# Encoder layer with gated convolution, chunk attention, memory attention and feed-forward

A Trainium2 kernel in Tile, and a series of changes to it. Each change is traced through the code, then its result is given.

Each weight block is a job: `load` brings it into a `wraw` tile by a DMA on the sync queue, `split` makes a float32r high part and a low part, and PE multiplies these with equally split activations, leaving out only the low-by-low product. `run_jobs` keeps loads three jobs ahead and splits two jobs ahead, and after each job it takes entries from `side`, which holds normalization, convolution and attention work. Activations live in 14 slots of tag "A", and PSUM is shared by four "mm" and four "sd" tiles. Tracked reads and writes order the engines, a tile waits at its first write until a slot of its tag has been released, and `after` keeps accumulation groups that share a bank in order.

## The reference

~~~python
import math
import jax, jax.numpy as jnp
from jax import lax
import numpy as np
D_MODEL = 2048
BATCH = 1
SEQ = 256
DEPTH = 1
CHUNK = 64
N_MEM = 256
N_BRANCH = 3
D_CONV = D_MODEL // 2
CONV_WIDTH = 31
ATTN_HEAD_DIM = 64
D_ATTN = D_MODEL // 2
N_ATTN_HEADS = D_ATTN // ATTN_HEAD_DIM
LEFT_CHUNKS = 8
BAND = LEFT_CHUNKS + 1
MAX_REL = 256
N_MEM_HEADS = 4
D_MEM = D_MODEL // 2
MEM_HEAD_DIM = D_MEM // N_MEM_HEADS
D_FF = ((8 * D_MODEL // 3 + 255) // 256) * 256
FFN_CONV_WIDTH = 3
D_IN = 2 * D_CONV + 3 * D_ATTN + D_MEM + N_BRANCH * D_MODEL
SPLITS = (2 * D_CONV, 2 * D_CONV + 3 * D_ATTN, 2 * D_CONV + 3 * D_ATTN + D_MEM)
EPS = 1e-6
NEG_INF = -1e30
kernel_name = 'hybrid_gated_conv_chunkattn_mem_encoder'
def rmsnorm(x, g):
    xf = x.astype(jnp.float32)
    y = xf * lax.rsqrt(jnp.mean(xf * xf, axis=-1, keepdims=True) + EPS)
    return (y * g.astype(jnp.float32)).astype(x.dtype)
def layernorm(x, g, b):
    xf = x.astype(jnp.float32)
    mu = jnp.mean(xf, axis=-1, keepdims=True)
    var = jnp.mean(jnp.square(xf - mu), axis=-1, keepdims=True)
    y = (xf - mu) * lax.rsqrt(var + EPS)
    return (y * g.astype(jnp.float32) + b.astype(jnp.float32)).astype(x.dtype)
def causal_dwconv(x, w, b):
    width = w.shape[0]
    ch = x.shape[-1]
    y = lax.conv_general_dilated(
        x, w[:, None, :].astype(x.dtype), window_strides=(1,),
        padding=[(width - 1, 0)], dimension_numbers=('NWC', 'WIO', 'NWC'),
        feature_group_count=ch)
    return y + b.astype(x.dtype)
def conv_module(u, conv_w, conv_b, ln_g, ln_b):
    a, gt = jnp.split(u, 2, axis=-1)
    h = a * jax.nn.sigmoid(gt)
    h = causal_dwconv(h, conv_w, conv_b)
    return jax.nn.silu(layernorm(h, ln_g, ln_b))
def chunk_attention(q, k, v, rel_bias):
    b, s, h, hd = q.shape
    nc = s // CHUNK
    qc = q.reshape(b, nc, CHUNK, h, hd)
    pad = ((0, 0), (LEFT_CHUNKS, 0), (0, 0), (0, 0), (0, 0))
    kp = jnp.pad(k.reshape(b, nc, CHUNK, h, hd), pad)
    vp = jnp.pad(v.reshape(b, nc, CHUNK, h, hd), pad)
    band_idx = jnp.arange(nc)[:, None] + jnp.arange(BAND)[None, :]
    kb = kp[:, band_idx].reshape(b, nc, BAND * CHUNK, h, hd)
    vb = vp[:, band_idx].reshape(b, nc, BAND * CHUNK, h, hd)
    scores = jnp.einsum('bcqhd,bckhd->bhcqk', qc, kb).astype(jnp.float32) * (hd ** -0.5)
    qi = jnp.arange(CHUNK)[:, None]
    km = jnp.arange(BAND * CHUNK)[None, :]
    dist = LEFT_CHUNKS * CHUNK + qi - km
    rel_idx = jnp.clip(dist, -MAX_REL, MAX_REL) + MAX_REL
    bias = rel_bias.astype(jnp.float32)[:, rel_idx]
    valid = jnp.repeat(band_idx >= LEFT_CHUNKS, CHUNK, axis=1)
    scores = scores + bias[None, :, None, :, :]
    scores = jnp.where(valid[None, None, :, None, :], scores, NEG_INF)
    p = jax.nn.softmax(scores, axis=-1).astype(v.dtype)
    out = jnp.einsum('bhcqk,bckhd->bcqhd', p, vb)
    return out.reshape(b, s, h * hd)
def memory_attention(q, km, vm):
    b, s, h, hd = q.shape
    scores = jnp.einsum('bshd,bmhd->bhsm', q, km).astype(jnp.float32) * (hd ** -0.5)
    p = jax.nn.softmax(scores, axis=-1).astype(vm.dtype)
    out = jnp.einsum('bhsm,bmhd->bshd', p, vm)
    return out.reshape(b, s, h * hd)
def setup_inputs(seed: int = 0) -> dict:
    key = jax.random.key(seed)
    ks = jax.random.split(key, 24)
    def nrm(k, shape, scale):
        return jax.random.normal(k, shape, jnp.float32) * scale
    def gain(k, shape):
        return 1.0 + 0.05 * jax.random.normal(k, shape, jnp.float32)
    L = DEPTH
    return {
        'x': nrm(ks[0], (BATCH, SEQ, D_MODEL), 1.0),
        'mem': nrm(ks[1], (BATCH, N_MEM, D_MODEL), 1.0),
        'mix_norm_g': gain(ks[2], (L, D_MODEL)),
        'mem_norm_g': gain(ks[3], (L, D_MODEL)),
        'w_in': nrm(ks[4], (L, D_MODEL, D_IN), D_MODEL ** -0.5),
        'gate_b': nrm(ks[5], (L, N_BRANCH * D_MODEL), 0.1),
        'conv_w': nrm(ks[6], (L, CONV_WIDTH, D_CONV), CONV_WIDTH ** -0.5),
        'conv_b': nrm(ks[7], (L, D_CONV), 0.02),
        'conv_ln_g': gain(ks[8], (L, D_CONV)),
        'conv_ln_b': nrm(ks[9], (L, D_CONV), 0.02),
        'w_conv_out': nrm(ks[10], (L, D_CONV, D_MODEL), D_CONV ** -0.5),
        'rel_bias': nrm(ks[11], (L, N_ATTN_HEADS, 2 * MAX_REL + 1), 0.1),
        'w_attn_out': nrm(ks[12], (L, D_ATTN, D_MODEL), D_ATTN ** -0.5),
        'w_mem_kv': nrm(ks[13], (L, D_MODEL, 2 * D_MEM), D_MODEL ** -0.5),
        'w_mem_out': nrm(ks[14], (L, D_MEM, D_MODEL), D_MEM ** -0.5),
        'w_o': nrm(ks[15], (L, D_MODEL, D_MODEL), D_MODEL ** -0.5),
        'ffn_norm_g': gain(ks[16], (L, D_MODEL)),
        'w_up': nrm(ks[17], (L, D_MODEL, 2 * D_FF), D_MODEL ** -0.5),
        'ffn_conv_w': nrm(ks[18], (L, FFN_CONV_WIDTH, 2 * D_FF), FFN_CONV_WIDTH ** -0.5),
        'ffn_conv_b': nrm(ks[19], (L, 2 * D_FF), 0.02),
        'w_down': nrm(ks[20], (L, D_FF, D_MODEL), D_FF ** -0.5),
        'final_norm_g': gain(ks[21], (D_MODEL,)),
    }
def reference(x, mem, mix_norm_g, mem_norm_g, w_in, gate_b, conv_w, conv_b, conv_ln_g, conv_ln_b,
              w_conv_out, rel_bias, w_attn_out, w_mem_kv, w_mem_out, w_o, ffn_norm_g, w_up,
              ffn_conv_w, ffn_conv_b, w_down, final_norm_g):
    b, s, d = x.shape
    h = x
    for l in range(DEPTH):
        xn = rmsnorm(h, mix_norm_g[l])
        proj = xn @ w_in[l]
        u_conv, qkv, q_mem, gates = jnp.split(proj, SPLITS, axis=-1)
        y_conv = conv_module(u_conv, conv_w[l], conv_b[l], conv_ln_g[l], conv_ln_b[l]) @ w_conv_out[l]
        q, k, v = jnp.split(qkv.reshape(b, s, 3, N_ATTN_HEADS, ATTN_HEAD_DIM), 3, axis=2)
        y_attn = chunk_attention(q[:, :, 0], k[:, :, 0], v[:, :, 0], rel_bias[l]) @ w_attn_out[l]
        mn = rmsnorm(mem, mem_norm_g[l])
        kv = (mn @ w_mem_kv[l]).reshape(b, mem.shape[1], 2, N_MEM_HEADS, MEM_HEAD_DIM)
        qm = q_mem.reshape(b, s, N_MEM_HEADS, MEM_HEAD_DIM)
        y_mem = memory_attention(qm, kv[:, :, 0], kv[:, :, 1]) @ w_mem_out[l]
        g = jax.nn.sigmoid(gates + gate_b[l]).reshape(b, s, N_BRANCH, d)
        merged = g[:, :, 0] * y_conv + g[:, :, 1] * y_attn + g[:, :, 2] * y_mem
        h = h + merged @ w_o[l]
        hn = rmsnorm(h, ffn_norm_g[l])
        up = causal_dwconv(hn @ w_up[l], ffn_conv_w[l], ffn_conv_b[l])
        val, gt = jnp.split(up, 2, axis=-1)
        h = h + (jax.nn.silu(gt) * val) @ w_down[l]
    return rmsnorm(h, final_norm_g)
_drawn_inputs = setup_inputs
def setup_inputs(seed=0):
    import zlib
    import numpy as np
    out = dict(_drawn_inputs(seed))
    spreads = {}
    factors = {'mem_norm_g': 8.0,
     'gate_b': 3.985,
     'conv_b': 3.682,
     'conv_ln_g': 10.957,
     'conv_ln_b': 28.165,
     'rel_bias': 25.822,
     'ffn_conv_b': 12.656,
     'ffn_norm_g': 5.098}
    for name, (base, spread) in spreads.items():
        noise = np.random.default_rng([zlib.crc32(name.encode()), seed]).standard_normal(out[name].shape)
        drawn = base * np.exp(spread * noise) if base else spread * noise
        out[name] = __import__('jax').numpy.asarray(drawn.astype(out[name].dtype))
    for name, factor in factors.items():
        out[name] = (out[name] * factor).astype(out[name].dtype)
    return out
~~~

## The kernel

This version passes the check below.

~~~python
from collections import deque
from contextlib import ExitStack
import concourse.bass as bass
import concourse.tile as tile
from concourse import mybir
from concourse.masks import make_identity
F32 = mybir.dt.float32
F32R = mybir.dt.float32r
AF = mybir.ActivationFunctionType
ALU = mybir.AluOpType
AX = mybir.AxisListType
PSUM = bass.MemoryType.PSUM
P = 128
D = 2048
T = 256
KT = D // P
DB = D // 2
BT = DB // P
D_FF = 5632
FT = D_FF // P
NH = 16
CW = 31
EPS = 1e-6
NEG = -1e30
_PAR = [("mem_g", KT), ("mix_g", KT), ("gate_b", 3 * KT), ("conv_w", BT * CW), ("conv_b", BT), ("ln_g", BT),
        ("ln_b", BT), ("ffn_g", KT), ("fin_g", KT), ("ffn_w", 2 * FT * 3), ("ffn_b", 2 * FT)]
PAR, _n = {}, 0
for _k, _c in _PAR:
    PAR[_k] = _n
    _n += _c
NPAR = _n
THIRDS = [(0, 16), (16, 16), (32, 12)]
def build(ctx, tc, d, out):
    nc = tc.nc
    const = ctx.enter_context(tc.tile_pool(name="const", bufs=1))
    wp = ctx.enter_context(tc.tile_pool(name="wp", bufs=3))
    ap_ = ctx.enter_context(tc.tile_pool(name="acts", bufs=14))
    sm = ctx.enter_context(tc.tile_pool(name="small", bufs=2))
    ps = ctx.enter_context(tc.tile_pool(name="ps", bufs=4, space=PSUM))
    def big(name, dtype=F32):
        return ap_.tile([P, 8, T], dtype, name=name, tag="A")
    def t2(name, shape=(P, 2, T)):
        return sm.tile(list(shape), F32, name=name, tag="t2", bufs=8)
    def t1(name, shape=(P, T)):
        return sm.tile(list(shape), F32, name=name, tag="t1", bufs=4)
    def t3(name):
        return sm.tile([P, 768], F32, name=name, tag="t3", bufs=5)
    def main_ps(name, shape=(P, 2, T)):
        return ps.tile(list(shape), F32, name=name, tag="mm", bufs=4)
    def side_ps(name, shape):
        return ps.tile(list(shape), F32, name=name, tag="sd", bufs=4)
    par = const.tile([P, NPAR], F32, name="par")
    ones = const.tile([P, P], F32, name="ones")
    onesb = const.tile([P, P], F32, name="onesb")
    ident = const.tile([P, P], F32, name="ident")
    def pc(name, i=0):
        c = PAR[name] + i
        return par[:, c:c + 1]
    def kt(pair, k):
        return pair[k // 8][:, k % 8, :]
    def after(ins, prev):
        if prev is not None:
            tc.add_manual_dep(ins.ins, prev.ins.name,
                              mybir.DependencyInfo(mybir.DependencyClass.NoSync, mybir.DependencyReason.DATA),
                              reason="psum group order")
    def group(prev, mms):
        last = None
        for i, (o, l, r) in enumerate(mms):
            last = nc.tensor.matmul(o, l, r, start=(i == 0), stop=(i == len(mms) - 1))
            if i == 0:
                after(last, prev)
        return last
    def split(src, hi, lo):
        nc.scalar.activation(hi, src, AF.Copy)
        nc.vector.tensor_tensor(out=lo, in0=src, in1=hi.bitcast(F32), op=ALU.subtract)
    jobs = []
    side = deque()
    LOADS, SPLITS = 3, 2
    def job(src, use, budget=1):
        jobs.append([src, use, budget, None, None])
    def load(j, pieces=1):
        n = j[0].shape[1]
        j[3] = wp.tile([P, n], F32, name="wraw", tag="raw", bufs=3)
        for i in range(pieces):
            sl = slice(i * n // pieces, (i + 1) * n // pieces)
            nc.sync.dma_start(j[3][:, sl], j[0][:, sl])
    def split_w(j, pieces=1):
        n = j[0].shape[1]
        hi = wp.tile([P, n], F32R, name="whi", tag="hi", bufs=3)
        lo = wp.tile([P, n], F32R, name="wlo", tag="lo", bufs=2)
        for i in range(pieces):
            sl = slice(i * n // pieces, (i + 1) * n // pieces)
            split(j[3][:, sl], hi[:, sl], lo[:, sl])
        j[4] = (hi, lo)
    state = {"loaded": 0, "split": 0, "run": 0}
    def advance(upto_load, upto_split):
        while state["loaded"] < min(upto_load, len(jobs)):
            load(jobs[state["loaded"]])
            state["loaded"] += 1
        while state["split"] < min(upto_split, len(jobs)):
            split_w(jobs[state["split"]])
            state["split"] += 1
    def run_jobs(n):
        for _ in range(n):
            i = state["run"]
            advance(i + 1 + LOADS, i + 1 + SPLITS)
            j = jobs[i]
            j[1](*j[4])
            j[4] = j[3] = None
            state["run"] += 1
            for _ in range(j[2]):
                if side:
                    side.popleft()()
    def drain():
        while side:
            side.popleft()()
    def ws_mms(o, hi, lo, xh, xl, nk, base=0, col=0, stride=P):
        h = [hi[:, base + k * stride + col:base + k * stride + col + P] for k in range(nk)]
        l = [lo[:, base + k * stride + col:base + k * stride + col + P] for k in range(nk)]
        mms = []
        for k in range(nk):
            mms += [(o, h[k], kt(xh, k)), (o, h[k], kt(xl, k))]
        return mms + [(o, l[k], kt(xh, k)) for k in range(nk)]
    def ws_pair(srcs, xh, xl, nk, evac, budget=1):
        st = {}
        def use(i):
            def f(hi, lo):
                if i == 0:
                    st["o"] = main_ps("mm_ps")
                    st["last"] = None
                st["last"] = group(st["last"], ws_mms(st["o"][:, i, :], hi, lo, xh, xl, nk))
                if i == 1:
                    evac(st["o"])
            return f
        for i in (0, 1):
            job(srcs[i], use(i), budget)
    def xs_group(srcs, xh, xl, evac, budget=1):
        st = {}
        def use(g):
            def f(hi, lo):
                if g == 0:
                    st["o"] = [main_ps("mm_ps", (P, 512)) for _ in range(2)]
                w3 = [(hi[:, k * 512:(k + 1) * 512], lo[:, k * 512:(k + 1) * 512]) for k in range(4)]
                for t in range(2):
                    ts = slice(t * P, (t + 1) * P)
                    mms = []
                    for k in range(4):
                        a, b = kt(xh, g * 4 + k)[:, ts], kt(xl, g * 4 + k)[:, ts]
                        mms += [(a, w3[k][0]), (b, w3[k][0])]
                    for k in range(4):
                        mms.append((kt(xh, g * 4 + k)[:, ts], w3[k][1]))
                    for i, (a, w) in enumerate(mms):
                        nc.tensor.matmul(st["o"][t], a, w, start=(g == 0 and i == 0),
                                         stop=(g == 3 and i == len(mms) - 1))
                if g == 3:
                    evac(st["o"])
            return f
        for g in range(4):
            job(srcs[g], use(g), budget)
    def newton(v, name, shape=(P, T)):
        r = sm.tile(list(shape), F32, name=name, tag=name, bufs=1)
        t = t1("nt", shape)
        nc.scalar.activation(t, v, AF.Sqrt)
        nc.vector.reciprocal(out=r, in_=t)
        t = t1("nt", shape)
        nc.vector.tensor_tensor(out=t, in0=r, in1=r, op=ALU.mult)
        nc.vector.tensor_tensor(out=t, in0=t, in1=v, op=ALU.mult)
        nc.vector.tensor_scalar(t, t, -0.5, 1.5, op0=ALU.mult, op1=ALU.add)
        nc.vector.tensor_tensor(out=r, in0=r, in1=t, op=ALU.mult)
        return r
    def rstd_bc(ssum, name, w=None):
        o = side_ps("st_ps", (P, T))
        nc.tensor.matmul(o, ones if w is None else w, ssum, start=True, stop=True)
        v = t1("nv")
        nc.vector.tensor_scalar(v, o, EPS, None, op0=ALU.add)
        return newton(v, name)
    def sum_squares(tiles, n, name):
        acc = t2(name)
        for i in range(n):
            if i == 0:
                nc.scalar.activation(acc, tiles(i), AF.Square)
                continue
            s = t2("sq")
            nc.scalar.activation(s, tiles(i), AF.Square)
            nc.vector.tensor_tensor(out=acc, in0=acc, in1=s, op=ALU.add)
        o = t1(name + "f")
        nc.vector.tensor_tensor(out=o, in0=acc[:, 0, :], in1=acc[:, 1, :], op=ALU.add)
        return o
    def pair2(tiles):
        return lambda i: tiles[i // 4][:, (i % 4) * 2:(i % 4) * 2 + 2, :]
    memr = [big("memr") for _ in range(2)]
    nc.scalar.dma_start(par[:, 0:2 * KT], d["par"][:, 0:2 * KT])
    for i in range(2):
        for q in range(2):
            nc.scalar.dma_start(memr[i][:, q * 4:q * 4 + 4, :], d["memT"][:, i * 8 + q * 4:i * 8 + q * 4 + 4, :])
    nc.scalar.dma_start(par[:, 2 * KT:], d["par"][:, 2 * KT:])
    nc.gpsimd.memset(ones, 1.0 / D)
    nc.gpsimd.memset(onesb, 1.0 / DB)
    make_identity(nc, ident)
    mh = [big("mh", F32R) for _ in range(2)]
    ml = [big("ml", F32R) for _ in range(2)]
    kmT = big("kmT")
    vm = ap_.tile([P, 2, DB], F32, name="vm", tag="A")
    xh = [None, None]
    xl = [None, None]
    S = {}
    def km_evac(m):
        def f(o):
            nc.vector.tensor_tensor(out=kmT[:, m:m + 2, :], in0=o,
                                    in1=S["mem_r"][:, None, :].broadcast_to([P, 2, T]), op=ALU.mult)
        return f
    for m in range(0, BT, 2):
        ws_pair([d["w_mk"][m], d["w_mk"][m + 1]], mh, ml, KT, km_evac(m))
    def vm_evac(g):
        def f(o):
            for t in range(2):
                nc.scalar.activation(vm[:, t, g * 512:(g + 1) * 512], o[t], AF.Copy, scale=S["mem_rt"][:, t:t + 1])
        return f
    for g in range(2):
        xs_group([d["w_mv"][g, q] for q in range(4)], mh, ml, vm_evac(g))
    load(jobs[0], 4)
    state["loaded"] = 1
    advance(3, 0)
    def mem_split(k):
        nc.scalar.activation(kt(mh, k), kt(memr, k), AF.Copy, scale=pc("mem_g", k))
        nc.vector.scalar_tensor_tensor(out=kt(ml, k), in0=kt(memr, k), scalar=pc("mem_g", k),
                                       in1=kt(mh, k).bitcast(F32), op0=ALU.mult, op1=ALU.subtract)
    hi0 = wp.tile([P, KT * P], F32R, name="whi", tag="hi", bufs=3)
    lo0 = wp.tile([P, KT * P], F32R, name="wlo", tag="lo", bufs=2)
    for q in range(4):
        sl = slice(q * 4 * P, (q + 1) * 4 * P)
        split(jobs[0][3][:, sl], hi0[:, sl], lo0[:, sl])
        for k in range(q * 4, q * 4 + 4):
            mem_split(k)
    jobs[0][4] = (hi0, lo0)
    state["split"] = 1
    advance(3, 2)
    def mem_stats():
        ssum = sum_squares(pair2(memr), 8, "ss")
        S["mem_r"] = rstd_bc(ssum, "rstd")
        o = side_ps("st_ps", (P, 2))
        nc.tensor.matmul(o[:, 0:1], ssum[:, 0:P], ones[:, 0:1], start=True, stop=True)
        nc.tensor.matmul(o[:, 1:2], ssum[:, P:T], ones[:, 0:1], start=True, stop=True)
        v = t1("nv", (P, 2))
        nc.vector.tensor_scalar(v, o, EPS, None, op0=ALU.add)
        S["mem_rt"] = newton(v, "rstdt", (P, 2))
    mem_stats()
    def x_load():
        xr = [big("xr") for _ in range(2)]
        S["xr"] = xr
        for i in range(2):
            nc.sync.dma_start(xr[i], d["xT"][:, i * 8:i * 8 + 8, :])
    def x_stats():
        ssum = sum_squares(pair2(S["xr"]), 8, "ss")
        S["x_r"] = rstd_bc(ssum, "rstdx")
    def x_norm(i):
        def f():
            if xh[i] is None:
                xh[i], xl[i] = big("xh", F32R), big("xl", F32R)
            for k in range(8):
                v = S["xr"][i][:, k, :]
                nc.vector.scalar_tensor_tensor(out=v, in0=v, scalar=pc("mix_g", i * 8 + k), in1=S["x_r"],
                                               op0=ALU.mult, op1=ALU.mult)
            for k in range(0, 8, 4):
                split(S["xr"][i][:, k:k + 4, :], xh[i][:, k:k + 4, :], xl[i][:, k:k + 4, :])
        return f
    side.extend([x_load, x_stats, x_norm(0), x_norm(1)])
    n_mem = len(jobs)
    run_jobs(n_mem - LOADS)
    drain()
    S.pop("xr")
    qmT = big("qmT")
    def qm_evac(m):
        def f(o):
            nc.scalar.activation(qmT[:, m:m + 2, :], o, AF.Copy, scale=1.0 / 16.0)
        return f
    for m in range(0, BT, 2):
        ws_pair([d["w_qm"][m], d["w_qm"][m + 1]], xh, xl, KT, qm_evac(m))
    run_jobs(len(jobs) - LOADS - state["run"])
    del mh, ml, memr
    mah = big("mah", F32R)
    mal = big("mal", F32R)
    def softmax_parts(s, mx, parts, rs):
        for i, sl in enumerate(parts):
            nc.scalar.activation(s[:, sl], s[:, sl], AF.Exp, bias=mx[:, i:i + 1], accum_out=rs[:, i:i + 1])
    def mem_head(h, qmT, kmT, vm):
        st = {}
        def a():
            o = side_ps("sd_ps", (P, 2, T))
            last = None
            for t in range(2):
                last = group(last, [(o[:, t, :], qmT[:, 2 * h + k, t * P:(t + 1) * P], kmT[:, 2 * h + k, :])
                                    for k in range(2)])
            mx = t1("mx", (P, 2))
            nc.vector.tensor_reduce(out=mx, in_=o, axis=AX.X, op=ALU.max, negate=True)
            p = t2("mp")
            rs = t1("rs", (P, 2))
            for t in range(2):
                nc.scalar.activation(p[:, t, :], o[:, t, :], AF.Exp, bias=mx[:, t:t + 1], accum_out=rs[:, t:t + 1])
            ri = t1("ri", (P, 2))
            nc.vector.reciprocal(out=ri, in_=rs)
            for t in range(2):
                nc.vector.tensor_scalar(p[:, t, :], p[:, t, :], ri[:, t:t + 1], None, op0=ALU.mult)
            st["p"] = p
        def b():
            p = st["p"]
            o = side_ps("sd_ps", (P, 2, T))
            for m in range(2):
                for t in range(2):
                    nc.tensor.transpose(o[:, m, t * P:(t + 1) * P], p[:, t, m * P:(m + 1) * P], ident)
            pt = t2("mpt")
            nc.scalar.activation(pt, o, AF.Copy)
            o = side_ps("sd_ps", (P, 2, T))
            last = None
            for f in range(2):
                c = (2 * h + f) * P
                last = group(last, [(o[:, f, :], vm[:, m, c:c + P], pt[:, m, :]) for m in range(2)])
            split(o, mah[:, 2 * h:2 * h + 2, :], mal[:, 2 * h:2 * h + 2, :])
        return [a, b]
    for h in range(4):
        side.extend(mem_head(h, qmT, kmT, vm))
    ch = big("ch")
    ca = big("ca")
    def conv_taps(i, s0, s1):
        def f():
            for s in range(s0, s1):
                w = pc("conv_w", i * CW + CW - 1 - s)
                if s == 0:
                    nc.vector.tensor_scalar(ca[:, i, :], ch[:, i, :], w, pc("conv_b", i), op0=ALU.mult, op1=ALU.add)
                else:
                    nc.vector.scalar_tensor_tensor(out=ca[:, i, s:], in0=ch[:, i, :T - s], scalar=w,
                                                   in1=ca[:, i, s:], op0=ALU.mult, op1=ALU.add)
        return f
    def u_evac(i):
        def f(o):
            g = t1("sg")
            nc.scalar.activation(g, o[:, 1, :], AF.Sigmoid)
            nc.vector.tensor_tensor(out=ch[:, i, :], in0=o[:, 0, :], in1=g, op=ALU.mult)
            for s in range(0, CW, 8):
                side.append(conv_taps(i, s, min(s + 8, CW)))
        return f
    for i in range(BT):
        ws_pair([d["w_u"][i], d["w_u"][BT + i]], xh, xl, KT, u_evac(i))
    run_jobs(len(jobs) - LOADS - state["run"])
    qT = big("qT")
    kT = big("kT")
    vt = ap_.tile([P, 2, DB], F32, name="vt", tag="A")
    def rev(a):
        dims = [list(x) for x in a.ap]
        assert dims[-1] == [1, T]
        return bass.AP(a.tensor, a.offset + P - 1, dims[:-1] + [[P, 2], [-1, P]])
    def q_evac(m):
        def f(o):
            for i in range(2):
                nc.scalar.activation(qT[:, m + i, :].rearrange("p (a b) -> p a b", a=2), rev(o[:, i, :]),
                                     AF.Copy, scale=0.125)
        return f
    def k_evac(m):
        def f(o):
            nc.scalar.activation(kT[:, m:m + 2, :], o, AF.Copy)
        return f
    def v_evac(g):
        def f(o):
            for t in range(2):
                nc.scalar.activation(vt[:, t, g * 512:(g + 1) * 512], o[t], AF.Copy)
        return f
    ah = al = None
    def layer_norm():
        st = {}
        def total(src, w):
            a = t2("ta", (P, 2, T))
            b = t2("tb", (P, 2, T))
            nc.vector.tensor_tensor(out=a, in0=src[:, 0:2, :], in1=src[:, 2:4, :], op=ALU.add)
            nc.vector.tensor_tensor(out=b, in0=src[:, 4:6, :], in1=src[:, 6:8, :], op=ALU.add)
            nc.vector.tensor_tensor(out=a, in0=a, in1=b, op=ALU.add)
            o = t1("to")
            nc.vector.tensor_tensor(out=o, in0=a[:, 0, :], in1=a[:, 1, :], op=ALU.add)
            return o
        def mean():
            s = total(ca, onesb)
            o = side_ps("st_ps", (P, T))
            nc.tensor.matmul(o, onesb, s, start=True, stop=True)
            nc.vector.tensor_tensor(out=ca, in0=ca, in1=o[:, None, :].broadcast_to([P, 8, T]), op=ALU.subtract)
            nc.scalar.activation(ch, ca, AF.Square)
        def var():
            s = total(ch, onesb)
            r = rstd_bc(s, "rstdx", onesb)
            nc.vector.tensor_tensor(out=ca, in0=ca, in1=r[:, None, :].broadcast_to([P, 8, T]), op=ALU.mult)
        def act():
            for i in range(BT):
                nc.scalar.activation(ch[:, i, :], ca[:, i, :], AF.Silu, bias=pc("ln_b", i), scale=pc("ln_g", i))
        def out_(i):
            def f():
                split(ch[:, i:i + 4, :], S["cvh"][:, i:i + 4, :], S["cvl"][:, i:i + 4, :])
            return f
        return [mean, var, act, out_(0), out_(4)]
    for m in range(0, BT, 2):
        ws_pair([d["w_q"][m], d["w_q"][m + 1]], xh, xl, KT, q_evac(m))
    for m in range(0, BT, 2):
        ws_pair([d["w_k"][m], d["w_k"][m + 1]], xh, xl, KT, k_evac(m))
    for g in range(2):
        xs_group([d["w_v"][g, q] for q in range(4)], xh, xl, v_evac(g))
    run_jobs(LOADS)
    S["cvh"], S["cvl"] = big("cvh", F32R), big("cvl", F32R)
    side.extend(layer_norm())
    run_jobs(16)
    ath = big("ath", F32R)
    atl = big("atl", F32R)
    rb = d["rev_bias"]
    NB = 2 * T + 1
    def chunk_pair(i):
        st = {}
        def a():
            bias = t3("bias").rearrange("p (h k) -> p h k", h=2)
            nc.sync.dma_start(bias[:, :, 0:P],
                              bass.AP(rb.tensor, rb.offset + 2 * i * NB + 129, [[1, P], [NB, 2], [1, P]]))
            nc.sync.dma_start(bias[:, :, P:],
                              bass.AP(rb.tensor, rb.offset + 2 * i * NB + 1, [[1, P], [NB, 2], [1, T]]))
            s = t3("sc").rearrange("p (h k) -> p h k", h=2)
            for h in range(2):
                r = slice(64 * h, 64 * h + 64)
                o = side_ps("sd_ps", (P, P + T))
                nc.tensor.matmul(o[:, 0:P], qT[r, i, 0:P], kT[r, i, 0:P], start=True, stop=True)
                nc.tensor.matmul(o[:, P:], qT[r, i, P:T], kT[r, i, :], start=True, stop=True)
                nc.vector.tensor_tensor(out=s[:, h, :], in0=o, in1=bias[:, h, :], op=ALU.add)
            s0, s1 = s[:, :, 0:P], s[:, :, P:]
            nc.gpsimd.memset(s0[64:P, :, 64:P], NEG)
            nc.gpsimd.memset(s1[64:P, :, 192:T], NEG)
            mx = t1("mx", (P, 4))
            nc.vector.tensor_reduce(out=mx[:, 0:2], in_=s0, axis=AX.X, op=ALU.max, negate=True)
            nc.vector.tensor_reduce(out=mx[:, 2:4], in_=s1, axis=AX.X, op=ALU.max, negate=True)
            rs = t1("rs", (P, 4))
            parts = [s0[:, 0, :], s0[:, 1, :], s1[:, 0, :], s1[:, 1, :]]
            for j, q in enumerate(parts):
                nc.scalar.activation(q, q, AF.Exp, bias=mx[:, j:j + 1], accum_out=rs[:, j:j + 1])
            ri = t1("ri", (P, 4))
            nc.vector.reciprocal(out=ri, in_=rs)
            for j, q in enumerate(parts):
                nc.vector.tensor_scalar(q, q, ri[:, j:j + 1], None, op0=ALU.mult)
            st["s0"], st["s1"] = s0, s1
        def b():
            s0, s1 = st["s0"], st["s1"]
            o0 = side_ps("sd_ps", (P, 2, 2, P))
            for h in range(2):
                nc.tensor.transpose(o0[:, h, 0, :], s0[:, h, :], ident)
                nc.tensor.transpose(o0[:, h, 1, :], s1[:, h, 0:P], ident)
            o1 = side_ps("sd_ps", (P, 2, P))
            for h in range(2):
                nc.tensor.transpose(o1[:, h, :], s1[:, h, P:T], ident)
            pt = t3("pt")
            nc.scalar.activation(pt[:, 0:512].rearrange("p (h t q) -> p h t q", h=2, t=2), o0, AF.Copy)
            nc.scalar.activation(pt[:, 512:768].rearrange("p (h q) -> p h q", h=2), o1, AF.Copy)
            o = side_ps("sd_ps", (P, T))
            last = None
            for h in range(2):
                c = (2 * i + h) * 64
                r = slice(64 * h, 64 * h + 64)
                m = nc.tensor.matmul(o[r, :], vt[:, 0, c:c + 64], pt[:, h * 256:h * 256 + 256], start=True, stop=False)
                after(m, last)
                last = nc.tensor.matmul(o[r, P:T], vt[:, 1, c:c + 64], pt[:, 512 + h * P:512 + h * P + P],
                                        start=False, stop=True)
            hi, lo = ath[:, i, :].rearrange("p (a b) -> p a b", a=2), atl[:, i, :].rearrange("p (a b) -> p a b", a=2)
            split(rev(o), hi, lo)
        return [a, b]
    mgh = [None, None]
    mgl = [None, None]
    branches = [(0, "w_yc", None), (2, "w_ym", None), (1, "w_ya", None)]
    outs = {0: ([S["cvh"]], [S["cvl"]]), 1: ([ath], [atl]), 2: ([mah], [mal])}
    def gate_pair(pr):
        sig = {}
        st = {}
        def g_use(b):
            def evac(o):
                s = t2("sig")
                for i in range(2):
                    nc.scalar.activation(s[:, i, :], o[:, i, :], AF.Sigmoid, bias=pc("gate_b", b * KT + 2 * pr + i))
                sig[b] = s
            return evac
        def y_use(b, n):
            def f(hi, lo):
                o = main_ps("mm_ps")
                last = None
                for i in range(2):
                    last = group(last, ws_mms(o[:, i, :], hi, lo, outs[b][0], outs[b][1], 8, base=i * 8 * P))
                if n == 0:
                    st["m"] = t2("mrg")
                    nc.vector.tensor_tensor(out=st["m"], in0=o, in1=sig[b], op=ALU.mult)
                    return
                nc.vector.tensor_tensor(out=sig[b], in0=o, in1=sig[b], op=ALU.mult)
                nc.vector.tensor_tensor(out=st["m"], in0=st["m"], in1=sig[b], op=ALU.add)
                if n == 2:
                    q, k = pr // 4, 2 * (pr % 4)
                    if mgh[q] is None:
                        mgh[q], mgl[q] = big("mgh", F32R), big("mgl", F32R)
                    split(st["m"], mgh[q][:, k:k + 2, :], mgl[q][:, k:k + 2, :])
            return f
        gs = [lambda b=b: ws_pair([d["w_g"][b * KT + 2 * pr], d["w_g"][b * KT + 2 * pr + 1]], xh, xl, KT, g_use(b))
              for b, _, _ in branches]
        ys = [lambda b=b, w=w, n=n: job(d[w][pr], y_use(b, n)) for n, (b, w, _) in enumerate(branches)]
        return gs, ys
    pairs = [gate_pair(pr) for pr in range(8)]
    for g in pairs[0][0] + pairs[1][0][:0] + pairs[0][1]:
        g()
    for pr in range(1, 8):
        for g in pairs[pr][0] + pairs[pr][1]:
            g()
    run_jobs(8)
    for i in range(8):
        side.extend(chunk_pair(i))
    for _ in range(6):
        run_jobs(1)
        for _ in range(2):
            if side:
                side.popleft()()
    drain()
    run_jobs(len(jobs) - LOADS - state["run"])
    h = [big("h") for _ in range(2)]
    for i in range(2):
        nc.sync.dma_start(h[i], d["xT"][:, i * 8:i * 8 + 8, :])
    hgh = [None, None]
    hgl = [None, None]
    acc = {}
    def pr2(tiles, m):
        return tiles[m // 8][:, m % 8:m % 8 + 2, :]
    def add_square(src, key):
        if key not in acc:
            acc[key] = sm.tile([P, 2, T], F32, name="ssacc", tag="ssacc", bufs=1)
            nc.scalar.activation(acc[key], src, AF.Square)
            return
        s = t2("sq")
        nc.scalar.activation(s, src, AF.Square)
        nc.vector.tensor_tensor(out=acc[key], in0=acc[key], in1=s, op=ALU.add)
    def fold(key):
        o = t1("ssf")
        nc.vector.tensor_tensor(out=o, in0=acc[key][:, 0, :], in1=acc[key][:, 1, :], op=ALU.add)
        return o
    def o_evac(m):
        def f(o):
            if hgh[m // 8] is None:
                hgh[m // 8], hgl[m // 8] = big("hgh", F32R), big("hgl", F32R)
            hv = pr2(h, m)
            nc.vector.tensor_tensor(out=hv, in0=o, in1=hv, op=ALU.add)
            for i in range(2):
                k = m + i
                nc.scalar.activation(kt(hgh, k), kt(h, k), AF.Copy, scale=pc("ffn_g", k))
                nc.vector.scalar_tensor_tensor(out=kt(hgl, k), in0=kt(h, k), scalar=pc("ffn_g", k),
                                               in1=kt(hgh, k).bitcast(F32), op0=ALU.mult, op1=ALU.subtract)
            add_square(hv, "ffn")
            if m == KT - 2:
                S["ffn_r"] = rstd_bc(fold("ffn"), "rstd")
        return f
    for m in range(0, KT, 2):
        ws_pair([d["w_o"][m], d["w_o"][m + 1]], mgh, mgl, KT, o_evac(m))
    def ffn_third(n):
        k0, nk = THIRDS[n]
        fh = [None, None]
        fl = [None, None]
        def up_evac(j):
            def f(o):
                q, k = (j - k0) // 8, (j - k0) % 8
                if fh[q] is None:
                    fh[q], fl[q] = big("fh", F32R), big("fl", F32R)
                u = t2("u")
                nc.vector.tensor_tensor(out=u, in0=o, in1=S["ffn_r"][:, None, :].broadcast_to([P, 2, T]), op=ALU.mult)
                c = t2("c")
                for i, tl in enumerate((j, FT + j)):
                    w = [pc("ffn_w", tl * 3 + s) for s in range(3)]
                    nc.scalar.activation(c[:, i, :], u[:, i, :], AF.Identity, scale=w[2], bias=pc("ffn_b", tl))
                    for s in (1, 2):
                        nc.vector.scalar_tensor_tensor(out=c[:, i, s:], in0=u[:, i, :T - s], scalar=w[2 - s],
                                                       in1=c[:, i, s:], op0=ALU.mult, op1=ALU.add)
                g = t1("sg")
                nc.scalar.activation(g, c[:, 1, :], AF.Silu)
                nc.vector.tensor_tensor(out=g, in0=g, in1=c[:, 0, :], op=ALU.mult)
                split(g, fh[q][:, k, :], fl[q][:, k, :])
            return f
        def down_evac(m):
            def f(o):
                hv = pr2(h, m)
                nc.vector.tensor_tensor(out=hv, in0=o, in1=hv, op=ALU.add)
                if n == 2:
                    add_square(hv, "fin")
                    for i in range(2):
                        nc.scalar.activation(kt(h, m + i), kt(h, m + i), AF.Copy, scale=pc("fin_g", m + i))
            return f
        for j in range(k0, k0 + nk):
            ws_pair([d["w_up"][j], d["w_up"][FT + j]], hgh, hgl, KT, up_evac(j))
        w = d["w_da"][n] if n < 2 else d["w_db"]
        for m in range(0, KT, 2):
            ws_pair([w[m], w[m + 1]], fh, fl, nk, down_evac(m))
    for n in range(3):
        ffn_third(n)
        run_jobs(len(jobs) - LOADS - state["run"] if n < 2 else len(jobs) - state["run"])
    acc.pop("ffn")
    r = rstd_bc(fold("fin"), "rstd")
    for m in range(0, KT, 4):
        hv = h[m // 8][:, m % 8:m % 8 + 4, :]
        nc.vector.tensor_tensor(out=hv, in0=hv, in1=r[:, None, :].broadcast_to([P, 4, T]), op=ALU.mult)
        nc.sync.dma_start(out[:, m:m + 4, :], hv)
def kernel(x, mem, mix_norm_g, mem_norm_g, w_in, gate_b, conv_w, conv_b, conv_ln_g, conv_ln_b,
           w_conv_out, rel_bias, w_attn_out, w_mem_kv, w_mem_out, w_o, ffn_norm_g, w_up,
           ffn_conv_w, ffn_conv_b, w_down, final_norm_g):
    import numpy as np
    import concourse.bacc as bacc
    from concourse.bass_utils import run_bass_kernel_spmd
    c = np.ascontiguousarray
    def act(a):
        return c(np.asarray(a)[0].T.reshape(KT, P, T).transpose(1, 0, 2))
    def cols(a):
        return np.asarray(a).reshape(-1, P).T
    def taps(a):
        a = np.asarray(a)
        return a.reshape(a.shape[0], -1, P).transpose(2, 1, 0).reshape(P, -1)
    def ws(w):
        k, n = w.shape
        return c(w.reshape(k // P, P, n // P, P).transpose(2, 1, 0, 3)).reshape(n // P, P, k)
    def xs(w):
        return c(w.reshape(4, 4, P, 2, 512).transpose(3, 0, 2, 1, 4)).reshape(2, 4, P, 2048)
    def yw(w):
        w = np.asarray(w)[0]
        return c(w.reshape(8, P, 8, 2, P).transpose(2, 1, 3, 0, 4)).reshape(8, P, 2048)
    wi = np.asarray(w_in)[0]
    wkv = np.asarray(w_mem_kv)[0]
    wd = np.asarray(w_down)[0]
    arrays = {
        "par": c(np.concatenate([cols(mem_norm_g), cols(mix_norm_g), cols(gate_b), taps(np.asarray(conv_w)[0]),
                                 cols(conv_b), cols(conv_ln_g), cols(conv_ln_b), cols(ffn_norm_g), cols(final_norm_g),
                                 taps(np.asarray(ffn_conv_w)[0]), cols(ffn_conv_b)], axis=1)),
        "memT": act(mem), "xT": act(x),
        "w_mk": ws(wkv[:, :DB]), "w_mv": xs(wkv[:, DB:]),
        "w_u": ws(wi[:, :2 * DB]), "w_q": ws(wi[:, 2 * DB:3 * DB]), "w_k": ws(wi[:, 3 * DB:4 * DB]),
        "w_v": xs(wi[:, 4 * DB:5 * DB]), "w_qm": ws(wi[:, 5 * DB:6 * DB]), "w_g": ws(wi[:, 6 * DB:]),
        "w_yc": yw(w_conv_out), "w_ya": yw(w_attn_out), "w_ym": yw(w_mem_out),
        "rev_bias": c(np.asarray(rel_bias)[0][:, ::-1]),
        "w_o": ws(np.asarray(w_o)[0]), "w_up": ws(np.asarray(w_up)[0]),
        "w_da": np.stack([ws(wd[:2048]), ws(wd[2048:4096])]), "w_db": ws(wd[4096:]),
    }
    nc = bacc.Bacc("TRN2", target_bir_lowering=False, num_devices=1, dynamic_dma_scratch_size=1024)
    ins, feeds = {}, {}
    for name, a in arrays.items():
        ins[name] = nc.dram_tensor(f"in_{name}_dram", a.shape, F32, kind="ExternalInput").ap()
        feeds[f"in_{name}_dram"] = a
    out = nc.dram_tensor("out_0_dram", (P, KT, T), F32, kind="ExternalOutput").ap()
    with tile.TileContext(nc) as tc, ExitStack() as ctx:
        build(ctx, tc, ins, out)
    r = run_bass_kernel_spmd(nc, [feeds], core_ids=[0])
    o = r.results[0]["out_0_dram"]
    return c(o.transpose(2, 1, 0)).reshape(1, T, D)
~~~

## The check

Each version is built for the chip and then run in the instruction-level simulator with its race detector on. The run must end, and the outputs must be finite and agree with the reference within bounds. A version can fail by a data race (a PSUM bank conflict among them), a semaphore race, a deadlock, NaN or inf, wrong values, a read of memory that it has not written, or a refusal by the build. The simulator fills memory that was never written with NaN and refuses most reads of bytes that still belong to an earlier tile. Tile gives a tile its slot at its first write; tiles of one tag take their slots in the order in which the code first writes them, while other ready work may be reordered; a deadlock over slots is found when the kernel is built.

## Change 1, to the kernel above

~~~diff
--- before.py
+++ after.py
@@ -245,11 +245,11 @@
         nc.vector.tensor_scalar(v, o, EPS, None, op0=ALU.add)
         S["mem_rt"] = newton(v, "rstdt", (P, 2))
     mem_stats()
-    def x_load():
-        xr = [big("xr") for _ in range(2)]
-        S["xr"] = xr
-        for i in range(2):
-            nc.sync.dma_start(xr[i], d["xT"][:, i * 8:i * 8 + 8, :])
+    S["xr"] = [big("xr") for _ in range(2)]
+    def x_load(k):
+        def f():
+            nc.sync.dma_start(S["xr"][k // 8][:, k % 8:k % 8 + 4, :], d["xT"][:, k:k + 4, :])
+        return f
     def x_stats():
         ssum = sum_squares(pair2(S["xr"]), 8, "ss")
         S["x_r"] = rstd_bc(ssum, "rstdx")
@@ -264,7 +264,7 @@
             for k in range(0, 8, 4):
                 split(S["xr"][i][:, k:k + 4, :], xh[i][:, k:k + 4, :], xl[i][:, k:k + 4, :])
         return f
-    side.extend([x_load, x_stats, x_norm(0), x_norm(1)])
+    side.extend([lambda: None] * 3 + [x_load(k) for k in range(0, KT, 4)] + [x_stats, x_norm(0), x_norm(1)])
     n_mem = len(jobs)
     run_jobs(n_mem - LOADS)
     drain()
~~~

The change creates the `xr` tiles ahead of the side queue and replaces the single `x_load` with four half-tile loads queued behind three empty entries. Two things are to be checked: whether the four loads write all of both `xr` tiles before `x_stats` and `x_norm` read them, and whether the "A" slots can be granted in the resulting order of first writes without a circular wait.

`x_load(k)` is queued for k = 0, 4, 8 and 12, each closure with its own `k`. The four DMAs write chunks 0:4 and 4:8 of `xr[0]`, then 0:4 and 4:8 of `xr[1]`, which is all 16 chunks. `x_stats`, `x_norm(0)` and `x_norm(1)` stand behind them in `side`, and their reads of `S["xr"]` are tracked against those DMAs, so they wait for the data. The queue has 3 + 4 + 3 = 10 entries. `run_jobs(n_mem - LOADS)` runs 16 - 3 = 13 jobs and takes one entry after each, so all ten are emitted before any job reads `xh` or `xl`.

Counting jobs from 0, tag "A" is first written by two `memr`, four `mh` and `ml`, `kmT` in job 1, `xr[0]` after job 3, `xr[1]` after job 5, two `xh` and two `xl` after jobs 8 and 9, and `vm` in job 11. That is 14 tiles for `bufs=14`, so none waits. The fifteenth, `qmT`, can take a slot of `memr`, whose last readers are `mem_split` and `mem_stats`, emitted ahead of every job, and from there on the first writes come in the order of the passing kernel.

Verdict: it passes the check.

Result: the version passed the check.

## Change 2, to the kernel above

~~~diff
--- before.py
+++ after.py
@@ -50,6 +50,7 @@
     def side_ps(name, shape):
         return ps.tile(list(shape), F32, name=name, tag="sd", bufs=4)
     par = const.tile([P, NPAR], F32, name="par")
+    memg = const.tile([P, KT], F32, name="memg")
     ones = const.tile([P, P], F32, name="ones")
     onesb = const.tile([P, P], F32, name="onesb")
     ident = const.tile([P, P], F32, name="ident")
@@ -78,10 +79,12 @@
     LOADS, SPLITS = 3, 2
     def job(src, use, budget=1):
         jobs.append([src, use, budget, None, None])
-    def load(j, pieces=1):
+    def load(j, pieces=1, between=None):
         n = j[0].shape[1]
-        j[3] = wp.tile([P, n], F32, name="wraw", tag="raw", bufs=3)
+        j[3] = wp.tile([P, n], F32, name="wraw", tag="raw", bufs=2)
         for i in range(pieces):
+            if between:
+                between(i)
             sl = slice(i * n // pieces, (i + 1) * n // pieces)
             nc.sync.dma_start(j[3][:, sl], j[0][:, sl])
     def split_w(j, pieces=1):
~~~

The change lowers the `raw` weight buffers from three to two, declares a `const` tile `memg`, and gives `load` an optional `between` callback. Two things are to be checked: whether each `wraw` load issued ahead under `LOADS` can get its slot from splits that come later in the code, and whether `memg` and `between` leave every existing read and call of `load` unaffected.

`load(jobs[0], 4)` and `advance(3, 0)` emit three `wraw` loads for two slots, before any split. Job 2's load waits for job 0's slot, which the four `split(jobs[0][3][:, sl], hi0[:, sl], lo0[:, sl])` calls release. They read job 0's data, write unused `whi` and `wlo` slots, and need nothing from job 2, so this wait ends.

In `run_jobs`, turn i loads job i+3 while the slots hold jobs i+1 and i+2, so the load waits for the split of job i+1. That split was emitted earlier, for job 1 by `advance(3, 2)`. It needs the `wlo` slot of job i-1, released by matmuls on job i-1's own split weights. Each of these slot waits leads to a lower job number, so no circle can close.

`memg` appears only in its declaration, and a slot is given at a first write; `mem_split` reads `pc("mem_g", k)` from `par`. Both calls, `load(jobs[0], 4)` and `load(jobs[state["loaded"]])`, leave `between` at None, so `if between:` is skipped and every DMA is issued.

Verdict: it passes the check.

Result: the version passed the check.

## Change 3, to the kernel above

~~~diff
--- before.py
+++ after.py
@@ -411,19 +411,24 @@
     def chunk_pair(i):
         st = {}
         def a():
-            bias = t3("bias").rearrange("p (h k) -> p h k", h=2)
-            nc.sync.dma_start(bias[:, :, 0:P],
+            bias = t3("bias")
+            nc.sync.dma_start(bias[:, 0:256].rearrange("p (h k) -> p h k", h=2),
                               bass.AP(rb.tensor, rb.offset + 2 * i * NB + 129, [[1, P], [NB, 2], [1, P]]))
-            nc.sync.dma_start(bias[:, :, P:],
+            nc.sync.dma_start(bias[:, 256:768].rearrange("p (h k) -> p h k", h=2),
                               bass.AP(rb.tensor, rb.offset + 2 * i * NB + 1, [[1, P], [NB, 2], [1, T]]))
-            s = t3("sc").rearrange("p (h k) -> p h k", h=2)
+            s = t3("sc")
+            o0 = side_ps("sd_ps", (P, 2, P))
+            o1 = side_ps("sd_ps", (P, 2, T))
             for h in range(2):
                 r = slice(64 * h, 64 * h + 64)
-                o = side_ps("sd_ps", (P, P + T))
-                nc.tensor.matmul(o[:, 0:P], qT[r, i, 0:P], kT[r, i, 0:P], start=True, stop=True)
-                nc.tensor.matmul(o[:, P:], qT[r, i, P:T], kT[r, i, :], start=True, stop=True)
-                nc.vector.tensor_tensor(out=s[:, h, :], in0=o, in1=bias[:, h, :], op=ALU.add)
-            s0, s1 = s[:, :, 0:P], s[:, :, P:]
+                nc.tensor.matmul(o0[:, h, :], qT[r, i, 0:P], kT[r, i, 0:P], start=True, stop=True)
+            for h in range(2):
+                r = slice(64 * h, 64 * h + 64)
+                nc.tensor.matmul(o1[:, h, :], qT[r, i, P:T], kT[r, i, :], start=True, stop=True)
+            s0 = s[:, 0:256].rearrange("p (h k) -> p h k", h=2)
+            s1 = s[:, 256:768].rearrange("p (h k) -> p h k", h=2)
+            nc.vector.tensor_tensor(out=s0, in0=o0, in1=bias[:, 0:256].rearrange("p (h k) -> p h k", h=2), op=ALU.add)
+            nc.vector.tensor_tensor(out=s1, in0=o1, in1=bias[:, 256:768].rearrange("p (h k) -> p h k", h=2), op=ALU.add)
             nc.gpsimd.memset(s0[64:P, :, 64:P], NEG)
             nc.gpsimd.memset(s1[64:P, :, 192:T], NEG)
             mx = t1("mx", (P, 4))
~~~

The change lays out `bias` and `sc` by query block instead of by head and gathers both heads' scores in two PSUM tiles, `o0` and `o1`. Two things are to be checked: whether the `s0` and `s1` views match the bias columns, masks and reads in `b`, and whether both heads' `start=True` matmuls can share a bank with every score intact when the vector adds read it.

`bias` and `s` both cut 768 columns at 256: two heads of 128 keys, then two heads of 256. The masks `s0[64:P, :, 64:P]` and `s1[64:P, :, 192:T]` and the reads `s0[:, h, :]`, `s1[:, h, 0:P]` and `s1[:, h, P:T]` index head and key through the same views. The layout agrees.

`o0` takes 2 × 128 × 4 bytes = 1 KiB per partition, one bank. Head 1's `start=True` clears bits, not head 0's data, and no product accumulates later, so the flags lose nothing.

The operands sit at partitions 0 to 63 for head 0 and 64 to 127 for head 1: two row tiles, each writing all 128 partitions of that bank. The loop issues them back to back, to disjoint columns and with no wait between them, and the vector add comes after both. The Trainium skill, "TensorE: Matmul & The Clock Gate", has such tiles run concurrently, about 4 ns apart; "PSUM — Partial Sum Buffer" forbids different row tiles one bank and quadrant at once, an error from 4 columns up. These write 128 columns each, so the two writes of `o0` race, and the loop over `o1` repeats the fault behind it.

Verdict: it fails with a data race.

Result: the version failed with a data race.

~~~text
PsumBankConflict: PSUM bank conflict (core 0): PE WRITE(sd_ps_3906) and the earlier PE WRITE(sd_ps_3906) both use PSUM bank 3, partitions 0-31, and nothing orders them: the earlier instruction is PE instruction #2791 and engine PE is only synchronized with PE instructions through #2717. PSUM collision: two Tensor Engine matmuls from different row tiles (stationary operands at SBUF partitions 0 and 64, tiling mode 64x128) write the same PSUM bank quadrant (partitions 0-127 and 0-127) without ordering. The PE array runs different row tiles of one tiling mode concurrently; on trn2 this is NRT error 1004 (PSUM_COLLISION) at 4 or more fp32 columns per matmul and silently wrong sums at 1-2 columns. Order the two with a semaphore wait, or put them on different banks. (neuron-cc's scheduler fences such pairs, in a pass concourse does not run; Tile serializes the accesses to each PSUM bank.)
[cut]
~~~

## Change 4, on top of change 2

~~~diff
--- before.py
+++ after.py
@@ -81,7 +81,7 @@
         jobs.append([src, use, budget, None, None])
     def load(j, pieces=1, between=None):
         n = j[0].shape[1]
-        j[3] = wp.tile([P, n], F32, name="wraw", tag="raw", bufs=2)
+        j[3] = wp.tile([P, n], F32, name="wraw", tag="raw", bufs=3)
         for i in range(pieces):
             if between:
                 between(i)
@@ -117,9 +117,9 @@
     def drain():
         while side:
             side.popleft()()
-    def ws_mms(o, hi, lo, xh, xl, nk, base=0, col=0, stride=P):
-        h = [hi[:, base + k * stride + col:base + k * stride + col + P] for k in range(nk)]
-        l = [lo[:, base + k * stride + col:base + k * stride + col + P] for k in range(nk)]
+    def ws_mms(o, hi, lo, xh, xl, nk, base=0, by_tile=False):
+        h = [hi[:, base + k * P:base + k * P + P] for k in range(nk)]
+        l = [lo[:, base + k * P:base + k * P + P] for k in range(nk)]
         mms = []
         for k in range(nk):
             mms += [(o, h[k], kt(xh, k)), (o, h[k], kt(xl, k))]
~~~

The change returns the `raw` weight buffers to three and replaces the `col` and `stride` parameters of `ws_mms` with fixed `P` steps and an unread `by_tile` flag. Two things are to be checked: whether every caller of `ws_mms` still selects the same weight slices, and whether three `raw` buffers fit in SBUF beside the other pools and the unwritten `memg`.

`ws_mms` is called in two places. `ws_pair` passes `st["o"][:, i, :], hi, lo, xh, xl, nk`, and `y_use` adds `base=i * 8 * P`; both left `col` at 0 and `stride` at `P`. The old start `base + k * stride + col` was therefore `base + k * P`, with width `P`, and the new slices have the same start and width. With `base=8 * P` and k from 0 to 7 they cover columns 1024 to 2047 of a 2048-column tile.

Per partition, a weight tile is 8 KiB, so 3 `raw`, 3 `hi` and 2 `lo` take 64 KiB, and `acts` takes 14 × 8 = 112 KiB. In `small`, t2, t1 and t3 take 16 + 4 + 15 KiB, and `ssacc`, `rstd` and `rstdx` take 4 KiB, beside an `rstdt` of 8 bytes. `const` holds 736 columns of `par` and three 512-byte tiles, 4.4 KiB. The sum is 219.4 KiB of the 224 KiB in the Trainium skill, "SBUF — State Buffer", and the descriptor scratch is cut by `dynamic_dma_scratch_size=1024`. The unwritten `memg` adds only 64 bytes, so three `raw` buffers fit.

Verdict: it passes the check.

Result: the version passed the check.

## Change 5, on top of change 4

~~~diff
--- before.py
+++ after.py
@@ -50,7 +50,6 @@
     def side_ps(name, shape):
         return ps.tile(list(shape), F32, name=name, tag="sd", bufs=4)
     par = const.tile([P, NPAR], F32, name="par")
-    memg = const.tile([P, KT], F32, name="memg")
     ones = const.tile([P, P], F32, name="ones")
     onesb = const.tile([P, P], F32, name="onesb")
     ident = const.tile([P, P], F32, name="ident")
@@ -79,17 +78,15 @@
     LOADS, SPLITS = 3, 2
     def job(src, use, budget=1):
         jobs.append([src, use, budget, None, None])
-    def load(j, pieces=1, between=None):
+    def load(j, pieces=1):
         n = j[0].shape[1]
         j[3] = wp.tile([P, n], F32, name="wraw", tag="raw", bufs=3)
         for i in range(pieces):
-            if between:
-                between(i)
             sl = slice(i * n // pieces, (i + 1) * n // pieces)
             nc.sync.dma_start(j[3][:, sl], j[0][:, sl])
     def split_w(j, pieces=1):
         n = j[0].shape[1]
-        hi = wp.tile([P, n], F32R, name="whi", tag="hi", bufs=3)
+        hi = wp.tile([P, n], F32R, name="whi", tag="hi", bufs=2)
         lo = wp.tile([P, n], F32R, name="wlo", tag="lo", bufs=2)
         for i in range(pieces):
             sl = slice(i * n // pieces, (i + 1) * n // pieces)
@@ -123,8 +120,12 @@
         mms = []
         for k in range(nk):
             mms += [(o, h[k], kt(xh, k)), (o, h[k], kt(xl, k))]
-        return mms + [(o, l[k], kt(xh, k)) for k in range(nk)]
-    def ws_pair(srcs, xh, xl, nk, evac, budget=1):
+            if by_tile:
+                mms.append((o, l[k], kt(xh, k)))
+        if not by_tile:
+            mms += [(o, l[k], kt(xh, k)) for k in range(nk)]
+        return mms
+    def ws_pair(srcs, xh, xl, nk, evac, budget=1, first=False):
         st = {}
         def use(i):
             def f(hi, lo):
~~~

The change removes `memg` and `between`, cuts the `hi` buffers from three to two, and adds an optional by-tile matmul order to `ws_mms` and a `first` parameter to `ws_pair`. Two things are to be checked: whether splits running ahead under `SPLITS` can obtain a `whi` slot without a circular wait on matmuls, and whether the default `ws_mms` path still emits every product once.

Turn i of `run_jobs` splits job i+2 before it emits job i's matmuls. With two `whi` slots that split would wait for those matmuls, which read job i's own `hi` and `lo`, split earlier. `wlo` already waits in this way with `bufs=2`, so two slots close no circle.

With `by_tile=False` the loop adds `2 * nk` products and `if not by_tile:` adds `nk` more, 48 for `nk` = 16, each once and in the old order.

A third place decides. `hi0 = wp.tile([P, KT * P], F32R, name="whi", tag="hi", bufs=3)` is unchanged and runs first, since `advance(3, 0)` has a split limit of 0. After `state["split"] = 1`, `advance(3, 2)` calls `split_w(jobs[1])`, which asks pool `wp` for `tag="hi", bufs=2`. Tiles of one tag share one set of slots, and that set has one count; here `hi` is asked for with 3 and then with 2, while `lo` has 2 on both lines. The request in `split_w` contradicts the set that `hi0` opened, and the build stops there, before any scheduling.

Verdict: the build refuses it.

Result: the version was refused by the build.

~~~text
AssertionError: In a pool, same tags must have the same bufs, align_bytes and offset, but bufs 2 != 3 or align_bytes 32 != 32 or offset None != None for hi
  line 649, in kernel: build(ctx, tc, ins, out)
  line 241, in build: advance(3, 2)
  line 101, in advance: split_w(jobs[state["split"]])
  line 89, in split_w: hi = wp.tile([P, n], F32R, name="whi", tag="hi", bufs=2)
~~~
